# A change to a kernel

A Trainium2 kernel in Tile. Each change is traced through the code before it is run; then its result is given, and at the end why.

## The inputs

From the reference program:

~~~python
D_MODEL = 2048
BATCH = 1
SEQ = 256
DEPTH = 1
FOX_HEADS = 8
FOX_HD = 128
FOX_WIDTH = FOX_HEADS * FOX_HD
Q_BLOCK = 128
MLSTM_HEADS = 4
MLSTM_DQK = 128
MLSTM_DV = 256
MLSTM_QK_WIDTH = MLSTM_HEADS * MLSTM_DQK
MLSTM_V_WIDTH = MLSTM_HEADS * MLSTM_DV
MLSTM_CHUNK = 64
D_FF = 5632
CONV_W = 3
EPS = 1e-6
OFF_FQ = 0
OFF_FK = OFF_FQ + FOX_WIDTH
OFF_FV = OFF_FK + FOX_WIDTH
OFF_FF = OFF_FV + FOX_WIDTH
OFF_MQ = OFF_FF + FOX_HEADS
OFF_MK = OFF_MQ + MLSTM_QK_WIDTH
OFF_MV = OFF_MK + MLSTM_QK_WIDTH
OFF_MO = OFF_MV + MLSTM_V_WIDTH
OFF_MI = OFF_MO + MLSTM_V_WIDTH
OFF_MF = OFF_MI + MLSTM_HEADS
OFF_GA = OFF_MF + MLSTM_HEADS
OFF_GM = OFF_GA + D_MODEL
D_IN = OFF_GM + D_MODEL
kernel_name = "hybrid_fox_mlstm_convffn"
_drawn_inputs = setup_inputs
def setup_inputs(seed: int = 0) -> dict:
    key = jax.random.key(seed)
    ks = jax.random.split(key, 20)
    nrm = lambda k, shape, s: jax.random.normal(k, shape, jnp.float32) * s
    L = DEPTH
    return {
        "x": nrm(ks[0], (BATCH, SEQ, D_MODEL), 1.0),
        "norm1_g": 1.0 + nrm(ks[1], (L, D_MODEL), 0.1),
        "w_in": nrm(ks[2], (L, D_MODEL, D_IN), D_MODEL ** -0.5),
        "fox_f_bias": jnp.linspace(1.0, 4.0, FOX_HEADS, dtype=jnp.float32)[None] + nrm(ks[3], (L, FOX_HEADS), 0.1),
        "q_norm_g": 1.0 + nrm(ks[4], (L, FOX_HD), 0.1),
        "k_norm_g": 1.0 + nrm(ks[5], (L, FOX_HD), 0.1),
        "m_i_bias": nrm(ks[6], (L, MLSTM_HEADS), 0.1),
        "m_f_bias": jnp.linspace(3.0, 6.0, MLSTM_HEADS, dtype=jnp.float32)[None] + nrm(ks[7], (L, MLSTM_HEADS), 0.1),
        "m_norm_g": 1.0 + nrm(ks[8], (L, MLSTM_HEADS, MLSTM_DV), 0.1),
        "w_proj_a": nrm(ks[9], (L, FOX_WIDTH, D_MODEL), FOX_WIDTH ** -0.5),
        "w_proj_m": nrm(ks[10], (L, MLSTM_V_WIDTH, D_MODEL), MLSTM_V_WIDTH ** -0.5),
        "w_out": nrm(ks[11], (L, D_MODEL, D_MODEL), D_MODEL ** -0.5),
        "norm2_g": 1.0 + nrm(ks[12], (L, D_MODEL), 0.1),
        "w_up": nrm(ks[13], (L, D_MODEL, 2 * D_FF), D_MODEL ** -0.5),
        "conv_w": nrm(ks[14], (L, CONV_W, 2 * D_FF), CONV_W ** -0.5),
        "conv_b": nrm(ks[15], (L, 2 * D_FF), 0.02),
        "w_down": nrm(ks[16], (L, D_FF, D_MODEL), D_FF ** -0.5),
    }
def setup_inputs(seed=0):
    import zlib
    import numpy as np
    out = dict(_drawn_inputs(seed))
    spreads = {}
    factors = {'q_norm_g': 3.284, 'k_norm_g': 2.945, 'm_i_bias': 200.0, 'conv_b': 4.05}
    for name, (base, spread) in spreads.items():
        noise = np.random.default_rng([zlib.crc32(name.encode()), seed]).standard_normal(out[name].shape)
        drawn = base * np.exp(spread * noise) if base else spread * noise
        out[name] = __import__('jax').numpy.asarray(drawn.astype(out[name].dtype))
    for name, factor in factors.items():
        out[name] = (out[name] * factor).astype(out[name].dtype)
    return out
~~~

## The kernel

This version passes the check below.

~~~python
from contextlib import ExitStack, nullcontext
import numpy as np
import concourse.bass as bass
import concourse.tile as tile
from concourse import mybir
from concourse._compat import with_exitstack
from concourse.masks import make_causal_mask, make_identity, make_upper_triangular
F32 = mybir.dt.float32
F32R = mybir.dt.float32r
BF16 = mybir.dt.bfloat16
AF = mybir.ActivationFunctionType
ALU = mybir.AluOpType
AX = mybir.AxisListType
P = 128
D = 2048
S = 256
KD = D // P
FH, FD = 8, 128
MH, MDK, MDV = 4, 128, 256
FOXW = FH * FD
MW = MH * MDV
DFF = 5632
NF = DFF // P
EPS = 1e-6
BIG = 1e30
NG = 16
MOG = (348, 346, 346)
PLAIN = "p" * 8
G_PAIRS = "pSpSpSpp"
WO_PAIRS = "pSpSpppp"
Y_PAIRS = "p" + "Sp" * 10 + "p"
N_S = Y_PAIRS.count("S")
C_G1, C_G2, C_QG, C_KG, C_MG, C_CONV = 0, 16, 32, 33, 34, 42
CST = C_CONV + 2 * NF * 4
class Lazy:
    def __init__(self, f):
        self.f = f
    def __getitem__(self, i):
        return self.f(i)
@with_exitstack
def trunk(ctx: ExitStack, tc: tile.TileContext, a):
    nc = tc.nc
    const = ctx.enter_context(tc.tile_pool(name="const", bufs=1))
    wpool = ctx.enter_context(tc.tile_pool(name="wpool", bufs=3))
    big = ctx.enter_context(tc.tile_pool(name="big", bufs=1))
    work = ctx.enter_context(tc.tile_pool(name="work", bufs=2))
    dram = ctx.enter_context(tc.tile_pool(name="dram", bufs=1, space=bass.MemoryType.DRAM))
    psacc = ctx.enter_context(tc.tile_pool(name="psacc", bufs=4, space=bass.MemoryType.PSUM))
    psaux = ctx.enter_context(tc.tile_pool(name="psaux", bufs=4, space=bass.MemoryType.PSUM))
    def acc_tile(name):
        return psacc.tile([P, 512], F32, tag="acc", name=name)
    def aux_tile(name):
        return psaux.tile([P, 512], F32, tag="aux", name=name)
    def a8(name, shape, dtype=F32):
        return big.tile([P, *shape], dtype, tag="a8", bufs=15, name=name)
    def scratch(name, shape, tag="w2k", bufs=4):
        return work.tile(shape, F32, tag=tag, bufs=bufs, name=name)
    def junk_tile(n):
        return work.tile([P, 512], BF16, tag="junk", bufs=1, name="junk")[:, :n]
    def small(name, shape, bufs=4):
        return work.tile(shape, F32, tag=f"s_{name}", bufs=bufs, name=name)
    chunks, subs_of = [], []
    def add_chunk(ap, n, pieces=("whole", "whole")):
        subs_of.extend((len(chunks), i, kind) for i, kind in enumerate(pieces))
        chunks.append((ap, n, ap.tensor.name))
    def add_b(ap, n):
        for i in range(ap.shape[0]):
            add_chunk(ap[i], 4 * n)
    for i in range(8):
        add_chunk(a["w_mog0"][i], 2 * (MOG[0] + MOG[1]))
    add_b(a["w_mog1"], MOG[2])
    def add_pairs(ap, patterns):
        for i, kind in enumerate("".join(patterns)):
            pieces = ("b", "b21", "t13", "t24") if kind == "S" else ("whole", "whole")
            add_chunk(ap[i], 2048, pieces)
    for name in ("w_fox", "w_mqk", "w_mv"):
        add_b(a[name], 512)
    add_pairs(a["w_g"], [PLAIN] + [G_PAIRS] * 3)
    add_b(a["w_p"], 512)
    add_pairs(a["w_out"], [WO_PAIRS] * 2)
    n = len(subs_of)
    add_b(a["w_up"], 512)
    subs_of[n + 1], subs_of[n + 2] = subs_of[n + 2], subs_of[n + 1]
    add_pairs(a["w_dn"], [Y_PAIRS] * 2)
    raws, subs, s_tiles, last_of = {}, {}, {"of": None}, {}
    n_chunk = len(chunks)
    def load_chunk(i, part=None):
        if i >= n_chunk or (i in raws and part != 1):
            return
        src, n, _ = chunks[i]
        if i not in raws:
            raws[i] = wpool.tile([P, 2048], F32, tag="raw", bufs=3, name=f"raw{i}")
        c = slice(0, n) if part is None else slice(part * n // 2, (part + 1) * n // 2)
        nc.sync.dma_start(raws[i][:, c], src[:, c])
    def split_sub(j):
        if j >= len(subs_of) or j in subs:
            return
        i, s, kind = subs_of[j]
        load_chunk(i)
        if j < KD:
            put(hT[j][:, 0, :], hT[j][:, 1, :], xT[j], cst[:, C_G1 + j : C_G1 + j + 1])
        n = 512 if kind == "b21" else chunks[i][1] // 2
        raw, sums = raws[i], s_tiles.get("sums")
        if kind == "whole":
            src = raw[:, s * n : (s + 1) * n]
        elif kind == "b":
            src = raw[:, 512:1536]
            if s_tiles["of"] != chunks[i][2]:
                s_tiles["of"] = chunks[i][2]
                s_tiles["sums"] = a8(f"sums{i}", [2048])
            sums = s_tiles["sums"]
            with tc.issue_after(last_of["up"].ins) if "up" in last_of else nullcontext():
                nc.vector.tensor_tensor(
                    sums[:, :1024].rearrange("p (i c) -> p i c", i=2),
                    raw[:, :512].unsqueeze(1).to_broadcast([P, 2, 512]),
                    src.rearrange("p (i c) -> p i c", i=2), ALU.subtract,
                )
        elif kind == "b21":
            src = raw[:, 1536:]
            nc.vector.tensor_tensor(sums[:, 1024:1536], raw[:, 1024:1536], sums[:, :512], ALU.subtract)
        elif kind == "t13":
            src = sums[:, :1024]
            nc.vector.tensor_tensor(sums[:, 1536:], raw[:, 1536:], sums[:, 1024:1536], ALU.subtract)
        else:
            src = sums[:, 1024:]
        wh = wpool.tile([P, 1024], F32R, tag="wh", bufs=3, name=f"wh{j}")
        wl = wpool.tile([P, 1024], F32R, tag="wl", bufs=3, name=f"wl{j}")
        nc.scalar.activation(wh[:, :n], src, AF.Copy)
        nc.vector.tensor_tensor(wl[:, :n], src, wh[:, :n].bitcast(F32), ALU.subtract)
        subs[j] = (wh[:, :n], wl[:, :n])
    state = {"sub": 0}
    def next_sub(ahead=2):
        j = state["sub"]
        state["sub"] = j + 1
        i = subs_of[j][0]
        for c in range(i, i + 3):
            load_chunk(c)
        for q in range(j, j + ahead):
            split_sub(q)
        return subs.pop(j)
    tasks = []
    def run_tasks(n):
        for _ in range(min(n, len(tasks))):
            tasks.pop(0)()
    def put(hi, lo, src, scale=None):
        if scale is None:
            nc.scalar.activation(hi, src, AF.Copy)
            return nc.vector.tensor_tensor(lo, src, hi.bitcast(F32), ALU.subtract)
        else:
            nc.scalar.activation(hi, src, AF.Copy, scale=scale)
            nc.vector.scalar_tensor_tensor(
                out=lo, in0=src, scalar=scale, in1=hi.bitcast(F32), op0=ALU.mult, op1=ALU.subtract
            )
    def operand(name, n=KD):
        ts = [a8(f"{name}{i}", [4, 2, S], F32R) for i in range((n + 3) // 4)]
        return [ts[k // 4][:, k % 4] for k in range(n)], [
            ts[m // 2][:, 2 * (m % 2) : 2 * (m % 2) + 2] for m in range(n // 2)
        ]
    def put_pair(pair, src):
        return put(pair[:, :, 0, :], pair[:, :, 1, :], src.rearrange("p (k s) -> p k s", k=2))
    def put_sums(src, dst, keep):
        a11, a21, a12, a22 = (src[:, i * P : (i + 1) * P] for i in range(4))
        n = 4 if keep else 3
        sv = scratch("sv", [P, n * P])
        s2, s3, s4 = (sv[:, i * P : (i + 1) * P] for i in range(3))
        s1 = sv[:, 3 * P :] if keep else a21
        nc.vector.tensor_tensor(s3, a21, a11, ALU.subtract)
        nc.vector.tensor_tensor(s1, a21, a22, ALU.add)
        nc.vector.tensor_tensor(s2, s1, a11, ALU.subtract)
        nc.vector.tensor_tensor(s4, a12, s2, ALU.subtract)
        put(dst[0], dst[1], sv)
    def mm(out, lhsT, rhs, start, stop):
        nc.tensor.matmul(out, lhsT, rhs, start=start, stop=stop)
    def product_b(outs, act, k, wh, wl, first, last):
        for tok in range(2):
            t = slice(tok * P, (tok + 1) * P)
            for o, w in zip(outs[tok], wh):
                mm(o, act[k][:, 1, t], w, first, False)
            for o, w in zip(outs[tok], wh):
                mm(o, act[k][:, 0, t], w, False, False)
            for o, w in zip(outs[tok], wl):
                mm(o, act[k][:, 0, t], w, False, last)
    def block_b(name, act, n_k, n, k0=0, per_chunk=1, pool=acc_tile):
        outs = [[pool(f"{name}_{tok}")[:, :n]] for tok in range(2)]
        for k in range(0, n_k, 2):
            wh, wl = next_sub()
            for q in range(2):
                ws = slice(q * n, (q + 1) * n)
                product_b(
                    outs, act, k0 + k + q, [wh[:, ws]], [wl[:, ws]],
                    k + q == 0, k + q == n_k - 1,
                )
            if k % 4 == 2:
                run_tasks(per_chunk)
        return [o[0] for o in outs]
    def products_a(z, act, ks, wh, wl, first, last):
        for q, k in enumerate(ks):
            ws = slice(q * P, (q + 1) * P)
            mm(z, wh[:, ws], act[k].rearrange("p l s -> p (l s)"), first and q == 0, False)
            mm(z[:, :S], wl[:, ws], act[k][:, 0, :], False, last and q == len(ks) - 1)
    def half_a(z, act, s, tasks_per_sub=1):
        wh, wl = next_sub()
        products_a(z, act, range(8 * s, 8 * s + 8), wh, wl, s == 0, s == 1)
        run_tasks(tasks_per_sub)
    def block_a(name, act, pool=acc_tile):
        z = pool(name)
        for s in range(2):
            half_a(z, act, s)
        return z
    def s_block(name, pairs, s_ops, pattern, pools, dst, add=True, per_piece=0):
        q = [[pools[0](f"{name}q{tok}{h}") for h in range(2)] for tok in range(2)]
        ps, late, left = {}, [], pattern.count("S")
        n_s = left
        def prod(out, x, w, c, first, last):
            wh, wl = w[0][:, c * 512 : (c + 1) * 512], w[1][:, c * 512 : (c + 1) * 512]
            mm(out, x[1], wh, first, False)
            mm(out, x[0], wh, False, False)
            mm(out, x[0], wl, False, last)
        def piece():
            w = next_sub(3)
            for _ in range(min(2, len(late))):
                late.pop(0)()
            run_tasks(per_piece)
            return w
        def tt(o, x, y):
            late.append(lambda: nc.vector.tensor_tensor(o, x, y, ALU.add))
        for m, kind in enumerate(pattern):
            def op(i, tok):
                t = slice(tok * P, (tok + 1) * P)
                return pairs[m][:, i, 0, t], pairs[m][:, i, 1, t]
            if kind == "p":
                last = m == len(pattern) - 1
                ws = [piece(), piece()] if last else []
                todo = (
                    [(i, tok, h) for h in range(2) for tok in range(2) for i in range(2)] if last
                    else [(i, tok, h) for i in range(2) for h in range(2) for tok in range(2)]
                )
                for i, tok, h in todo:
                    if i == len(ws):
                        ws.append(piece())
                    prod(q[tok][h], op(i, tok), ws[i], 1 - h, m == 0 and i == 0, last and i == 1)
                continue
            first, last = left == n_s, left == 1
            left -= 1
            s1, s2, s3, s4 = s_ops[m]
            w = piece()
            if first:
                ps = {i: pools[1](f"{name}p{i}") for i in (1, 5, 7, 6)}
            prod(ps[1], op(0, 0), w, 0, first, last)
            prod(q[0][1], s4, w, 1, False, False)
            prod(q[0][0], op(1, 0), piece(), 0, False, False)
            w = piece()
            prod(ps[5], s1, w, 0, first, last)
            prod(ps[7], s3, w, 1, first, last)
            w = piece()
            prod(ps[6], s2, w, 0, first, last)
            prod(q[1][0], op(1, 1), w, 1, False, False)
            if not last:
                continue
            c11, c12, c21, c22 = (dst(tok, h) for tok in range(2) for h in range(2))
            u2 = scratch("u2", [P, 512])
            if add:
                u3 = scratch("u3", [P, 512])
                late.append(lambda: nc.scalar.activation(u2, ps[1], AF.Copy))
                tt(c11, c11, ps[1])
                tt(u2, u2, ps[6])
                tt(u3, u2, ps[7])
                tt(u2, u2, ps[5])
                tt(c21, c21, u3)
                tt(u3, u3, ps[5])
                tt(c12, c12, u2)
                tt(c22, c22, u3)
            else:
                late.append(lambda: nc.scalar.activation(c11, ps[1], AF.Copy))
                tt(u2, c11, ps[6])
                tt(c21, u2, ps[7])
                tt(c12, u2, ps[5])
                tt(c22, c21, ps[5])
        for f in late:
            f()
        return q
    def halves_added(z):
        t = scratch("sum", [P, S], tag="u1k", bufs=5)
        nc.scalar.activation(t, z[:, S:], AF.Copy)
        nc.vector.tensor_tensor(t, t, z[:, :S], ALU.add)
        return t
    cst = const.tile([P, CST], F32, name="cst")
    rows = const.tile([P, NG], F32, name="rows")
    nc.scalar.dma_start(cst[:, :C_CONV], a["cst"][:, :C_CONV])
    xts = [a8(f"xT{i}", [8, S]) for i in range(2)]
    xT = [xts[k // 8][:, k % 8] for k in range(KD)]
    hT, hT_pairs = operand("hT")
    def load_first(i):
        nc.sync.dma_start(
            xts[i // 4][:, 2 * (i % 4) : 2 * (i % 4) + 2, :], a["xT"][:, 2 * i : 2 * i + 2, :]
        )
        load_chunk(i, 0)
        load_chunk(i, 1)
    for i in range(4):
        load_first(i)
    warm = scratch("warm", [P, 512]).bitcast(BF16)[:, :512]
    nc.vector.memset(warm, 0.0)
    ps_warm = aux_tile("ps_warm")
    for _ in range(9):
        nc.tensor.matmul(ps_warm, warm[:, :P], warm, start=True, stop=True)
    first = small("first", [P, 1], 1)
    nc.vector.memset(first, 0.0)
    nc.scalar.activation(first, first, AF.Square)
    ident = const.tile([P, P], F32, name="ident")
    identb = const.tile([P, P], BF16, name="identb")
    upper = const.tile([P, P], F32, name="upper")
    ones = const.tile([P, P], F32, name="ones")
    mhalf = const.tile([P, 8], F32, name="mhalf")
    mask_qk = const.tile([P, P], BF16, name="mask_qk")
    mask_st = const.tile([P, P], BF16, name="mask_st")
    sel = const.tile([3 * 32, FH, P], BF16, name="sel")
    nFT = const.tile([3 * 32, S], BF16, name="nFT")
    MT = const.tile([3 * 32, S], BF16, name="MT")
    def when_there(x):
        return nc.gpsimd.tensor_copy(mhalf[:, :1], x[:, :1].bitcast(F32))
    def make_constants():
        nc.gpsimd.memset(mhalf, -0.5)
        make_identity(nc, ident)
        nc.gpsimd.memset(ones, 1.0)
        make_upper_triangular(nc, upper)
        make_identity(nc, identb)
        make_causal_mask(nc, mask_qk, mask_val=-BIG)
        nc.gpsimd.memset(mask_st, 0.0)
        nc.gpsimd.affine_select(
            out=mask_st, in_=mask_st, compare_op=ALU.is_ge, fill=BIG, base=0, pattern=[[1, P]],
            channel_multiplier=-1,
        )
        nc.gpsimd.memset(MT, 0.0)
        nc.gpsimd.memset(sel, 0.0)
        for i in range(3):
            nc.gpsimd.affine_select(
                out=sel, in_=sel, compare_op=ALU.not_equal, fill=1.0, base=-32 * i,
                pattern=[[-1, FH], [0, P]], channel_multiplier=1,
            )
    def bf16_parts(parts, rest):
        for i, p in enumerate(parts):
            nc.vector.tensor_copy(p, rest)
            if i < 2:
                nc.vector.tensor_tensor(rest, rest, p, ALU.subtract)
    def rsqrt_mean(out, ss, n, tmp):
        nc.vector.tensor_scalar(tmp, ss, 1.0 / n, EPS, ALU.mult, ALU.add)
        nc.gpsimd.tensor_tensor(out, tmp, mhalf[:, : out.shape[1]], ALU.pow)
    rb = const.tile([P, S], F32, name="rb")
    r1, r2 = const.tile([P, 2], F32, name="r1"), const.tile([P, 2], F32, name="r2")
    def add_squares(ss, x):
        nc.scalar.activation(junk_tile(512), x, AF.Square, accum_out=ss)
    def norm(r, ss, n):
        t, v = small("ss", [P, 2], 1), small("v", [P, 2], 1)
        nc.vector.tensor_reduce(t, ss, AX.X, ALU.add)
        rsqrt_mean(r, t, n, v)
    def as_rows(r):
        dg = scratch("dg", [P, S], tag="u1k", bufs=5)
        for tok in range(2):
            nc.vector.tensor_scalar_mul(dg[:, tok * P : (tok + 1) * P], ident, r[:, tok : tok + 1])
        ps = aux_tile("ps_rb")
        mm(ps[:, :S], ones, dg, True, True)
        nc.scalar.activation(rb, ps[:, :S], AF.Copy)
    og = a8("og", [2, MW])
    g16 = const.tile([P, 2, NG], F32, name="g16")
    def gate_evac(z, n, at, c0):
        for tok in range(2):
            r = r1[:, tok : tok + 1]
            if c0:
                nc.vector.scalar_tensor_tensor(
                    out=g16[:, tok, :], in0=z[tok][:, :NG], scalar=r, in1=rows, op0=ALU.mult,
                    op1=ALU.add,
                )
            nc.scalar.activation(og[:, tok, at : at + n - c0], z[tok][:, c0:n], AF.Sigmoid, scale=r)
    xt = [a8(f"xt{tok}", [D]) for tok in range(2)]
    ss1 = const.tile([P, 2, 4], F32, name="ss1")
    z = [[acc_tile(f"mog{c}_{tok}")[:, :n] for c, n in enumerate(MOG[:2])] for tok in range(2)]
    for k in range(KD):
        wh, wl = next_sub()
        for i in range(4, 8) if k == 0 else ():
            load_first(i)
        cols = [slice(0, MOG[0]), slice(MOG[0], MOG[0] + MOG[1])]
        product_b(z, hT, k, [wh[:, c] for c in cols], [wl[:, c] for c in cols], k == 0, k == KD - 1)
        if k == 5:
            with tc.issue_after(when_there(hT[6][:, 1, :]).ins):
                for tok in range(2):
                    nc.gpsimd.dma_start(xt[tok], a["x"][tok * P : (tok + 1) * P, :])
                make_constants()
        if k >= KD // 2:
            tok, q = divmod(k - KD // 2, 4)
            add_squares(ss1[:, tok, q : q + 1], xt[tok][:, q * 512 : (q + 1) * 512])
    nc.gpsimd.dma_start(rows, a["rows"].partition_broadcast(P))
    nc.gpsimd.dma_start(cst[:, C_CONV:], a["cst"][:, C_CONV:])
    tasks.extend([lambda: norm(r1, ss1, D), lambda: as_rows(r1)])
    z2 = block_b("mog2", hT, KD, MOG[2], pool=aux_tile)
    gate_evac([x[0] for x in z], MOG[0], 0, NG)
    gate_evac([x[1] for x in z], MOG[1], MOG[0] - NG, 0)
    gate_evac(z2, MOG[2], MOG[0] + MOG[1] - NG, 0)
    at4 = const.tile([P, 2, MH], F32, name="at4")
    em = const.tile([P, 2, MH], F32, name="em")
    logf = const.tile([P, 2, 12], F32, name="logf")
    Fs = const.tile([P, 2, 12], F32, name="Fs")
    aT, rowM = small("aT", [MH, S], 1), small("rowM", [MH, S], 1)
    def gates_a():
        x = g16[:, :, :12]
        e, u, l, c = (small(n, [P, 2, 12], 1) for n in ("ge", "gu", "gl", "gc"))
        nc.vector.scalar_tensor_tensor(
            out=c, in0=x, scalar=-1.0, in1=x, op0=ALU.mult, op1=ALU.min
        )
        nc.scalar.activation(e, c, AF.Exp)
        nc.vector.tensor_scalar_add(u, e, 1.0)
        nc.scalar.activation(l, u, AF.Ln)
        nc.vector.scalar_tensor_tensor(
            out=c, in0=u, scalar=-1.0, in1=e, op0=ALU.add, op1=ALU.subtract
        )
        nc.vector.reciprocal(u, u)
        nc.vector.tensor_tensor(c, c, u, ALU.mult)
        nc.vector.tensor_tensor(l, l, c, ALU.subtract)
        nc.vector.scalar_tensor_tensor(
            out=logf, in0=x, scalar=0.0, in1=l, op0=ALU.min, op1=ALU.subtract
        )
    def gates_b():
        ps = aux_tile("ps_F")
        mm(ps[:, 0:12], upper, logf[:, 0, :], True, True)
        mm(ps[:, 12:24], ones, logf[:, 0, :], True, False)
        mm(ps[:, 12:24], upper, logf[:, 1, :], False, True)
        nc.vector.tensor_copy(Fs.rearrange("p t c -> p (t c)"), ps[:, :24])
        nF, parts = small("nF", [P, 2, FH], 1), small("parts", [P, 2, 3, 32], 1)
        partb = work.tile([P, 3, 2, FH], BF16, tag="partb", bufs=1, name="partb")
        nc.vector.tensor_scalar_mul(nF, Fs[:, :, :FH], -1.0)
        bf16_parts([partb[:, i] for i in range(3)], nF)
        nc.gpsimd.memset(parts, 0.0)
        for i in range(3):
            nc.vector.tensor_copy(parts[:, :, i, :FH], partb[:, i])
        nc.vector.tensor_tensor(at4, g16[:, :, 12:16], Fs[:, :, FH:12], ALU.subtract)
        psn, psa = aux_tile("ps_nF"), aux_tile("ps_a")
        for tok in range(2):
            t = slice(tok * P, (tok + 1) * P)
            mm(psn[: 3 * 32, t], parts[:, tok].rearrange("p i h -> p (i h)"), ident, True, True)
            mm(psa[:MH, t], at4[:, tok, :], ident, True, True)
        nc.vector.tensor_copy(nFT, psn[: 3 * 32, :S])
        nc.vector.tensor_copy(aT, psa[:MH, :S])
        nc.vector.tensor_tensor_scan(rowM, aT, aT, 0.0, ALU.max, ALU.max)
    def gates_c():
        ps = aux_tile("ps_M")
        for tok in range(2):
            mm(ps[:, tok * MH : (tok + 1) * MH], rowM[:, tok * P : (tok + 1) * P],
               ident[:MH, :MH], True, True)
        bf16_parts([MT[32 * i : 32 * i + MH, :] for i in range(3)], rowM)
        m = small("m", [P, 2, MH], 1)
        nc.vector.tensor_tensor(
            m, Fs[:, :, FH:12], ps[:, : 2 * MH].rearrange("p (t h) -> p t h", h=MH), ALU.add
        )
        nc.scalar.activation(em, m, AF.Exp, scale=-1.0)
    tasks.extend([gates_a, gates_b, gates_c])
    qT, kT, fv = a8("qT", [FH, S]), a8("kT", [FH, S]), a8("fv", [2, FOXW])
    mqkT = a8("mqkT", [2, MH, S])
    mqT, mkT = mqkT[:, 0], mqkT[:, 1]
    mv = big.tile([P, 2, MH, MDV + 2], F32, tag="mv", name="mv")
    nc.gpsimd.memset(mv[:, :, :, MDV:], 1.0)
    def transpose4(src, name):
        ps = aux_tile(name)
        for i in range(4):
            nc.tensor.transpose(ps[:, i * P : (i + 1) * P], src[:, i * P : (i + 1) * P], ident)
        return ps.rearrange("p (i s) -> p i s", i=4)
    def qk_evac(z, dst, b, gcol, scale, name):
        for tok in range(2):
            r = r1[:, tok : tok + 1]
            ss, v, c = (small(n, [P, 4]) for n in ("qss", "qv", "qc"))
            for i in range(4):
                junk = junk_tile(P)
                nc.scalar.activation(
                    junk, z[tok][:, i * P : (i + 1) * P], AF.Square, scale=r,
                    accum_out=ss[:, i : i + 1],
                )
            rsqrt_mean(c, ss, FD, v)
            nc.vector.tensor_scalar_mul(c, c, r)
            qn = scratch("qn", [P, 512])
            nc.vector.tensor_tensor(
                qn.rearrange("p (i d) -> p i d", i=4), z[tok].rearrange("p (i d) -> p i d", i=4),
                c.unsqueeze(2).to_broadcast([P, 4, FD]), ALU.mult,
            )
            def finish(tok=tok, qn=qn):
                ps = transpose4(qn, f"ps_{name}{b}{tok}")
                g = cst[:, gcol : gcol + 1]
                out = dst[:, 4 * b : 4 * b + 4, tok * P : (tok + 1) * P]
                nc.vector.tensor_scalar(out, ps, g, scale, ALU.mult, ALU.mult)
            tasks.append(finish)
    for b in range(2):
        qk_evac(block_b(f"fq{b}", hT, KD, 512), qT, b, C_QG, FD**-0.5, "q")
    for b in range(2):
        qk_evac(block_b(f"fk{b}", hT, KD, 512), kT, b, C_KG, 1.0, "k")
    _, hN_pairs = operand("hN")
    g_sums = [m for m, kind in enumerate(G_PAIRS) if kind == "S"]
    g_ops = {}
    def whole(pair):
        v = scratch("gv", [P, 2, S])
        nc.vector.tensor_tensor(
            v, pair[:, :, 0, :].bitcast(F32), pair[:, :, 1, :].bitcast(F32), ALU.add
        )
        return v
    def normalised(m):
        v = whole(hT_pairs[m])
        nc.vector.tensor_tensor(v, v, rb.unsqueeze(1).to_broadcast([P, 2, S]), ALU.mult)
        put_pair(hN_pairs[m], v.rearrange("p k s -> p (k s)"))
    def gate_sums(m):
        i = g_sums.index(m)
        if i % 2 == 0:
            g_ops["tile"] = a8(f"gs{i}", [2, 2, 512], F32R)
        t, v = g_ops["tile"][:, i % 2], whole(hN_pairs[m])
        put_sums(v.rearrange("p k s -> p (k s)"), (t[:, 0], t[:, 1]), True)
        g_ops[m] = [
            (t[:, 0, c * P : (c + 1) * P], t[:, 1, c * P : (c + 1) * P]) for c in (3, 0, 1, 2)
        ]
    tasks.extend([lambda m=m: normalised(m) for m in range(KD // 2)])
    for b in range(2):
        z = block_b(f"fv{b}", hT, KD, 512)
        for tok in range(2):
            nc.scalar.activation(
                fv[:, tok, b * 512 : (b + 1) * 512], z[tok], AF.Copy, scale=r1[:, tok : tok + 1]
            )
    am, _ = operand("am")
    live = {}
    def fox0(h):
        ps = aux_tile(f"ps_s{h}")
        for q0, n, o in ((0, P, 0), (P, S, P)):
            out = ps[:, o : o + n]
            mm(out, qT[:, h, q0 : q0 + P], kT[:, h, :n], True, False)
            mm(out, sel[:, h, :], nFT[:, :n], False, False)
            mm(ps[:, o + q0 : o + q0 + P], identb, mask_qk, False, True)
        live["s", h] = ps
    def fox1(h):
        ps = live.pop(("s", h))
        p = scratch("p", [P, 512])
        nm, sm = small("nm", [P, 2]), small("sm", [P, 2])
        for i, sl in enumerate((slice(0, P), slice(P, P + S))):
            nc.vector.tensor_reduce(nm[:, i : i + 1], ps[:, sl], AX.X, ALU.max, negate=True)
            nc.scalar.activation(
                p[:, sl], ps[:, sl], AF.Exp, bias=nm[:, i : i + 1], accum_out=sm[:, i : i + 1]
            )
        nc.vector.reciprocal(sm, sm)
        for i, sl in enumerate((slice(0, P), slice(P, P + S))):
            nc.vector.tensor_scalar_mul(p[:, sl], p[:, sl], sm[:, i : i + 1])
        live["p", h] = p
    def fox2(h):
        p = live.pop(("p", h))
        ps = aux_tile(f"ps_t{h}")
        for i in range(3):
            nc.tensor.transpose(ps[:, i * P : (i + 1) * P], p[:, i * P : (i + 1) * P], ident)
        pT = scratch("pT", [P, 512])
        nc.vector.tensor_copy(pT[:, P : 2 * P], ps[:, P : 2 * P])
        nc.vector.tensor_copy(pT[:, 0:P], ps[:, 0:P])
        nc.vector.tensor_copy(pT[:, 2 * P : 3 * P], ps[:, 2 * P : 3 * P])
        live["pT", h] = pT
    def fox3(h):
        pT = live.pop(("pT", h))
        ps = aux_tile(f"ps_o{h}")
        e = slice(h * FD, (h + 1) * FD)
        mm(ps[:, :S], fv[:, 0, e], pT[:, :S], True, False)
        mm(ps[:, P:S], fv[:, 1, e], pT[:, S : S + P], False, True)
        put(am[h][:, 0, :], am[h][:, 1, :], ps[:, :S])
    def pipelined(stages, n):
        for t in range(n + len(stages) - 1):
            for i in range(len(stages) - 1, -1, -1):
                if 0 <= t - i < n:
                    tasks.append(lambda f=stages[i], h=t - i: f(h))
    pipelined((fox0, fox1, fox2, fox3), FH)
    for dst, scale, name in ((mqT, MDK**-0.5, "mq"), (mkT, 1.0, "mk")):
        for h in range(MH):
            t = halves_added(block_a(f"{name}{h}", hT))
            nc.vector.scalar_tensor_tensor(
                out=dst[:, h, :], in0=t, scalar=scale, in1=rb, op0=ALU.mult, op1=ALU.mult
            )
    for b in range(2):
        z = block_b(f"mv{b}", hT, KD, 512, per_chunk=2)
        for tok in range(2):
            nc.scalar.activation(
                mv[:, tok, 2 * b : 2 * b + 2, :MDV],
                z[tok].rearrange("p (h e) -> p h e", h=2), AF.Copy, scale=r1[:, tok : tok + 1],
            )
    def ml0(h):
        ps, pm = aux_tile(f"ps_ks{h}"), aux_tile(f"ps_km{h}")
        for s0, n, o in ((0, S, 0), (P, P, S)):
            mm(ps[:, o : o + n], mkT[:, h, s0 : s0 + P], mqT[:, h, s0 : s0 + n], True, True)
            mm(pm[:, o : o + n], sel[:, h, :], MT[:, s0 : s0 + n], True, False)
            mm(pm[:, o : o + P], identb, mask_st, False, True)
        live["ks", h] = (ps, pm)
    def ml1(h):
        ps, pm = live.pop(("ks", h))
        w = scratch("wt", [P, 512])
        for i, sl in enumerate((slice(0, S), slice(S, S + P))):
            nc.scalar.activation(
                w[:, sl], pm[:, sl], AF.Exp, bias=at4[:, i, h : h + 1], scale=-1.0
            )
        nc.vector.tensor_tensor(w[:, : S + P], w[:, : S + P], ps[:, : S + P], ALU.mult)
        live["wt", h] = w
    def ml2(h):
        w = live.pop(("wt", h))
        n = MDV + 2
        out = [aux_tile(f"ps_n{h}{tok}") for tok in range(2)]
        mm(out[0][:, :n], w[:, :P], mv[:, 0, h, :], True, True)
        mm(out[1][:, :n], w[:, P:S], mv[:, 0, h, :], True, False)
        mm(out[1][:, :n], w[:, S : S + P], mv[:, 1, h, :], False, True)
        live["n", h] = out
    def ml3(h):
        out = live.pop(("n", h))
        dn, ss, v, c = (small(n, [P, 2]) for n in ("dn", "nss", "nv", "nc"))
        mo = scratch("mo", [P, 512])
        for tok in range(2):
            t = slice(tok, tok + 1)
            den = out[tok][:, MDV : MDV + 1]
            nc.vector.tensor_copy(v[:, t], den)
        nc.vector.scalar_tensor_tensor(
            out=dn, in0=v, scalar=-1.0, in1=v, op0=ALU.mult, op1=ALU.max
        )
        nc.vector.tensor_tensor(dn, dn, em[:, :, h], ALU.max)
        nc.vector.reciprocal(dn, dn)
        for tok in range(2):
            t = slice(tok, tok + 1)
            junk = junk_tile(MDV)
            nc.scalar.activation(
                junk, out[tok][:, :MDV], AF.Square, scale=dn[:, t], accum_out=ss[:, t]
            )
        rsqrt_mean(c, ss, MDV, v)
        nc.vector.tensor_tensor(c, c, dn, ALU.mult)
        for tok in range(2):
            nc.vector.scalar_tensor_tensor(
                out=mo[:, tok * MDV : (tok + 1) * MDV], in0=out[tok][:, :MDV],
                scalar=c[:, tok : tok + 1], in1=og[:, tok, h * MDV : (h + 1) * MDV],
                op0=ALU.mult, op1=ALU.mult,
            )
        live["mo", h] = mo
    def ml4(h):
        mo = live.pop(("mo", h))
        ps = aux_tile(f"ps_mt{h}")
        for tok in range(2):
            for i in range(2):
                nc.tensor.transpose(
                    ps[:, i * S + tok * P : i * S + (tok + 1) * P],
                    mo[:, tok * MDV + i * P : tok * MDV + (i + 1) * P], ident,
                )
        for i in range(2):
            c, k = C_MG + 2 * h + i, FH + 2 * h + i
            put(am[k][:, 0, :], am[k][:, 1, :], ps[:, i * S : (i + 1) * S], cst[:, c : c + 1])
    pipelined((ml0, ml1, ml2, ml3, ml4), MH)
    tasks.extend([lambda m=m: gate_sums(m) for m in g_sums])
    gates = []
    for b in range(4):
        gt = a8(f"gate{b}", [2, 1024])
        pools = (acc_tile, aux_tile) if b % 2 == 0 else (aux_tile, acc_tile)
        dst = lambda tok, h, gt=gt: gt[:, tok, h * 512 : (h + 1) * 512]
        q = s_block(f"g{b}", hN_pairs, g_ops, G_PAIRS if b else PLAIN, pools, dst, False, 2)
        if b == 0:
            run_tasks(len(tasks))
        for h in range(2):
            for tok in range(2):
                v, z = dst(tok, h), q[tok][h]
                if b:
                    nc.vector.tensor_tensor(v, v, z, ALU.add)
                nc.scalar.activation(v, v if b else z, AF.Sigmoid)
        gates.append(gt)
    mT, mT_pairs = operand("mT")
    wo_sums = [m for m, kind in enumerate(WO_PAIRS) if kind == "S"]
    wo_tile = a8("ws", [len(wo_sums), 2, 3 * P], F32R)
    wo_ops = {}
    def merged_pair(m, ms):
        ps = (aux_tile if m < 6 else acc_tile)(f"ps_m{m}")
        for i in range(2):
            for tok in range(2):
                c = (2 * m + i) % 4 * P
                nc.tensor.transpose(
                    ps[:, i * S + tok * P : i * S + (tok + 1) * P], ms[tok][:, c : c + P], ident
                )
        if m not in wo_sums:
            put_pair(mT_pairs[m], ps)
            return
        v = scratch("mv", [P, 512])
        nc.scalar.activation(v, ps, AF.Copy)
        t = wo_tile[:, wo_sums.index(m)]
        put_sums(v, (t[:, 0], t[:, 1]), False)
        put_pair(mT_pairs[m], v)
        wo_ops[m] = [(mT_pairs[m][:, 0, 0, P:], mT_pairs[m][:, 0, 1, P:])] + [
            (t[:, 0, c * P : (c + 1) * P], t[:, 1, c * P : (c + 1) * P]) for c in range(3)
        ]
    for b in range(4):
        if b % 2 == 0:
            mg = a8(f"mg{b}", [2, 2, 512])
        ms = [mg[:, b % 2, tok] for tok in range(2)]
        c = slice(b % 2 * 512, (b % 2 + 1) * 512)
        for g in range(2):
            z = block_b(f"p{g}{b}", am, 8, 512, k0=8 * g)
            for tok in range(2):
                gt = gates[2 * g + b // 2][:, tok, c]
                if g == 0:
                    nc.vector.tensor_tensor(ms[tok], z[tok], gt, ALU.mult)
                else:
                    t = scratch("mt", [P, 512])
                    nc.vector.tensor_tensor(t, z[tok], gt, ALU.mult)
                    nc.vector.tensor_tensor(ms[tok], ms[tok], t, ALU.add)
        tasks.extend([lambda m=m, ms=ms: merged_pair(m, ms) for m in (2 * b, 2 * b + 1)])
    x2 = [a8(f"x2{tok}", [D]) for tok in range(2)]
    xs = dram.tile([P, 2, D], F32, name="xs")
    for tok in range(2):
        nc.gpsimd.dma_start(x2[tok], a["x"][tok * P : (tok + 1) * P, :])
    h2, _ = operand("h2")
    ss2 = const.tile([P, 2, 4], F32, name="ss2")
    def transposed(k):
        ps = (aux_tile if k < KD // 2 else acc_tile)(f"ps_h{k}")
        for i in range(2):
            for tok in range(2):
                nc.tensor.transpose(
                    ps[:, i * S + tok * P : i * S + (tok + 1) * P],
                    x2[tok][:, (k + i) * P : (k + i + 1) * P], ident,
                )
        for i in range(2):
            c = C_G2 + k + i
            put(h2[k + i][:, 0, :], h2[k + i][:, 1, :], ps[:, i * S : (i + 1) * S], cst[:, c : c + 1])
    for b in range(2):
        pools = (aux_tile, acc_tile) if b == 0 else (acc_tile, aux_tile)
        dst = lambda tok, h, b=b: x2[tok][:, b * 1024 + h * 512 : b * 1024 + (h + 1) * 512]
        if b == 1:
            late_tasks = list(tasks)
            tasks.clear()
        q = s_block(f"wo{b}", mT_pairs, wo_ops, WO_PAIRS, pools, dst, True, 1 - b)
        if b == 1:
            for f in late_tasks:
                f()
        for h in range(2):
            for tok in range(2):
                v = dst(tok, h)
                nc.vector.tensor_tensor(v, v, q[tok][h], ALU.add)
                add_squares(ss2[:, tok, 2 * b + h : 2 * b + h + 1], v)
        for tok in range(2):
            c = slice(b * 1024, (b + 1) * 1024)
            nc.gpsimd.dma_start(xs[:, tok, c], x2[tok][:, c])
        tasks.extend([lambda k=k: transposed(k) for k in range(8 * b, 8 * b + 8, 2)])
    g_tiles, g_pairs = operand("ghl", NF)
    s_dram = dram.tile([P, N_S * 6 * P], F32R, name="s_dram")
    ubuf = [const.tile([P, S + 2], F32, name=f"u{i}") for i in range(3)]
    for u in ubuf:
        nc.gpsimd.memset(u[:, :2], 0.0)
    def up_evac(f, z):
        u = ubuf[f % 3]
        t = halves_added(z)
        nc.vector.tensor_tensor(u[:, 2:], t, rb, ALU.mult)
        w = [cst[:, C_CONV + 4 * f + i : C_CONV + 4 * f + i + 1] for i in range(4)]
        t = scratch("t", [P, S], tag="u1k", bufs=5)
        nc.scalar.activation(t, u[:, 2:], AF.Identity, scale=w[2], bias=w[3])
        for i in (1, 0):
            nc.vector.scalar_tensor_tensor(
                out=t, in0=u[:, i : i + S], scalar=w[i], in1=t, op0=ALU.mult, op1=ALU.add
            )
        return t
    ups = [aux_tile(f"up{i}") for i in range(2)]
    half_a(ups[0], h2, 0, 2)
    tasks.extend([lambda: norm(r2, ss2, D), lambda: as_rows(r2)])
    half_a(ups[1], h2, 0, 2)
    half_a(ups[0], h2, 1)
    half_a(ups[1], h2, 1)
    n_s = 0
    for j in range(NF):
        for i in range(2):
            z = ups[i] if j == 0 else block_a(f"up{2 * j + i}", h2, aux_tile)
            t = up_evac(2 * j + i, z)
            if i == 0:
                sg = scratch("sg", [P, S], tag="u1k", bufs=5)
                nc.scalar.activation(sg, t, AF.Silu)
        if j % 2 == 0:
            gv = scratch("gv", [P, 512])
        nc.vector.tensor_tensor(gv[:, (j % 2) * S : (j % 2 + 1) * S], sg, t, ALU.mult)
        if j % 2 == 0:
            continue
        m = j // 2
        if Y_PAIRS[m] == "S":
            se = big.tile([P, 2, 3 * P], F32R, tag="mv", name=f"se{m}")
            put_sums(gv, (se[:, 0], se[:, 1]), False)
            nc.gpsimd.dma_start(
                s_dram[:, n_s * 6 * P : (n_s + 1) * 6 * P], se.rearrange("p l c -> p (l c)")
            )
            n_s += 1
        last_of["up"] = put_pair(g_pairs[m], gv)
    s_pos = [m for m, kind in enumerate(Y_PAIRS) if kind == "S"]
    ring = []
    def load_sums():
        i = len(ring) % (N_S // 2) * 12 * P
        if len(ring) < N_S:
            ring.append(a8(f"s_ops{len(ring)}", [12 * P], F32R))
            nc.gpsimd.dma_start(ring[-1], s_dram[:, i : i + 12 * P])
    def sums_of(b, m):
        g, (r, i) = g_pairs[m], divmod(s_pos.index(m) + b * N_S, 2)
        if i == 0:
            load_sums()
        at = [ring[r][:, q * P : (q + 1) * P] for q in range(6 * i, 6 * i + 6)]
        return [(g[:, 0, 0, P:], g[:, 0, 1, P:])] + [(at[c], at[3 + c]) for c in range(3)]
    for _ in range(2):
        load_sums()
    for b in range(2):
        pools = (acc_tile, aux_tile) if b == 0 else (aux_tile, acc_tile)
        xr = big.tile([P, 2, 1024], F32, tag="mv", name=f"xr{b}")
        c0 = b * 1024
        nc.gpsimd.dma_start(xr, xs[:, :, c0 : c0 + 1024])
        dst = lambda tok, h, xr=xr: xr[:, tok, h * 512 : (h + 1) * 512]
        y_ops = Lazy(lambda m, b=b: sums_of(b, m))
        q = s_block(f"y{b}", g_pairs, y_ops, Y_PAIRS, pools, dst)
        for h in range(2):
            for tok in range(2):
                v = dst(tok, h)
                nc.vector.tensor_tensor(v, v, q[tok][h], ALU.add)
                c = c0 + h * 512
                nc.sync.dma_start(a["out"][tok * P : (tok + 1) * P, c : c + 512], v)
def _blocks(w, n, kt=4):
    k, cols = w.shape
    w = w.reshape(k // (kt * P), kt, P, cols // n, n).transpose(3, 0, 2, 1, 4)
    return np.ascontiguousarray(w).reshape(-1, P, kt * n)
def _pairs(w):
    k, n = w.shape
    w = w.reshape(k // (2 * P), 2, P, n // 1024, 2, 512)[:, :, :, :, ::-1]
    return np.ascontiguousarray(w.transpose(3, 0, 2, 1, 4, 5)).reshape(-1, P, 2048)
def _layout(i):
    w_in = np.asarray(i["w_in"])[0]
    o = np.cumsum([0, FOXW, FOXW, FOXW, FH, MH * MDK, MH * MDK, MW, MW, MH, MH, D, D])
    part = [w_in[:, o[n] : o[n + 1]] for n in range(12)]
    fq, fk, fv, ff, mq, mk, mv, mo, mi, mf, ga, gm = part
    mog = np.concatenate([ff, mf, mi, mo], axis=1)
    x = np.asarray(i["x"])[0]
    kp = lambda v: np.asarray(v).reshape(-1, P).T
    w_up = np.asarray(i["w_up"])[0]
    halves = lambda w: np.stack(
        [w[..., :DFF].reshape(*w.shape[:-1], NF, P), w[..., DFF:].reshape(*w.shape[:-1], NF, P)],
        axis=-2,
    ).reshape(*w.shape[:-1], 2 * DFF)
    conv = np.concatenate([np.asarray(i["conv_w"])[0], np.asarray(i["conv_b"])], axis=0)
    conv = halves(conv).reshape(4, 2 * NF, P).transpose(2, 1, 0).reshape(P, -1)
    cst = np.concatenate(
        [kp(i["norm1_g"]), kp(i["norm2_g"]), kp(i["q_norm_g"]), kp(i["k_norm_g"]),
         kp(i["m_norm_g"]), conv], axis=1
    )
    rows = np.concatenate(
        [np.asarray(i[n]).reshape(1, -1) for n in ("fox_f_bias", "m_f_bias", "m_i_bias")],
        axis=1,
    )
    return {
        "x": x,
        "xT": x.reshape(S, KD, P).transpose(2, 1, 0),
        "cst": cst,
        "rows": rows,
        "w_mog0": _blocks(mog[:, : MOG[0] + MOG[1]], MOG[0] + MOG[1], kt=2),
        "w_mog1": _blocks(mog[:, MOG[0] + MOG[1] :], MOG[2]),
        "w_fox": _blocks(np.concatenate([fq, fk, fv], axis=1), 512),
        "w_mqk": _blocks(np.concatenate([mq, mk], axis=1), P, kt=KD),
        "w_mv": _blocks(mv, 512),
        "w_g": _pairs(np.concatenate([ga, gm], axis=1)),
        "w_p": _blocks(np.concatenate([i["w_proj_a"][0], i["w_proj_m"][0]], axis=0), 512),
        "w_out": _pairs(np.asarray(i["w_out"])[0]),
        "w_up": _blocks(halves(w_up), P, kt=KD),
        "w_dn": _pairs(np.asarray(i["w_down"])[0]),
    }
def kernel(**inputs):
    import concourse.bacc as bacc
    from concourse.bass_utils import run_bass_kernel_spmd
    nc = bacc.Bacc("TRN2", target_bir_lowering=False, num_devices=1)
    arrays, aps = {}, {}
    for name, v in _layout(inputs).items():
        v = np.ascontiguousarray(v)
        arrays[f"in_{name}"] = v
        aps[name] = nc.dram_tensor(
            f"in_{name}", v.shape, mybir.dt.from_np(v.dtype), kind="ExternalInput"
        ).ap()
    aps["out"] = nc.dram_tensor("out_y", (S, D), F32, kind="ExternalOutput").ap()
    with tile.TileContext(nc) as tc:
        trunk(tc, aps)
    r = run_bass_kernel_spmd(nc, [arrays], core_ids=[0])
    return np.ascontiguousarray(r.results[0]["out_y"]).reshape(1, S, D)
~~~

## The check

Each version is built for the chip and then run in the instruction-level simulator with its race detector on. The run must end, and the outputs must be finite and agree with the reference within bounds. A version can fail by a data race, a semaphore race, a deadlock, NaN or inf, wrong values, a read of memory that it has not written, or a refusal by the build. The simulator fills memory that was never written with NaN and refuses most reads of bytes that still belong to an earlier tile. Tile gives a tile its slot at its first write; tiles of one tag take their slots in the order in which the code first writes them, while other ready work may be reordered; a deadlock over slots is found when the kernel is built.

## Change 1, to the kernel above

~~~diff
--- before.py
+++ after.py
@@ -345,7 +345,7 @@
     def rsqrt_mean(out, ss, n, tmp):
         nc.vector.tensor_scalar(tmp, ss, 1.0 / n, EPS, ALU.mult, ALU.add)
         nc.gpsimd.tensor_tensor(out, tmp, mhalf[:, : out.shape[1]], ALU.pow)
-    rb = const.tile([P, S], F32, name="rb")
+    rb, rb2 = (const.tile([P, S], F32, name=n) for n in ("rb", "rb2"))
     r1, r2 = const.tile([P, 2], F32, name="r1"), const.tile([P, 2], F32, name="r2")
     def add_squares(ss, x):
         nc.scalar.activation(junk_tile(512), x, AF.Square, accum_out=ss)
@@ -353,13 +353,15 @@
         t, v = small("ss", [P, 2], 1), small("v", [P, 2], 1)
         nc.vector.tensor_reduce(t, ss, AX.X, ALU.add)
         rsqrt_mean(r, t, n, v)
-    def as_rows(r):
+    def as_diagonals(r):
         dg = scratch("dg", [P, S], tag="u1k", bufs=5)
         for tok in range(2):
             nc.vector.tensor_scalar_mul(dg[:, tok * P : (tok + 1) * P], ident, r[:, tok : tok + 1])
+        return dg
+    def as_rows(dg, out):
         ps = aux_tile("ps_rb")
         mm(ps[:, :S], ones, dg, True, True)
-        nc.scalar.activation(rb, ps[:, :S], AF.Copy)
+        nc.scalar.activation(out, ps[:, :S], AF.Copy)
     og = a8("og", [2, MW])
     g16 = const.tile([P, 2, NG], F32, name="g16")
     def gate_evac(z, n, at, c0):
@@ -390,7 +392,7 @@
             add_squares(ss1[:, tok, q : q + 1], xt[tok][:, q * 512 : (q + 1) * 512])
     nc.gpsimd.dma_start(rows, a["rows"].partition_broadcast(P))
     nc.gpsimd.dma_start(cst[:, C_CONV:], a["cst"][:, C_CONV:])
-    tasks.extend([lambda: norm(r1, ss1, D), lambda: as_rows(r1)])
+    tasks.extend([lambda: norm(r1, ss1, D), lambda: as_rows(as_diagonals(r1), rb)])
     z2 = block_b("mog2", hT, KD, MOG[2], pool=aux_tile)
     gate_evac([x[0] for x in z], MOG[0], 0, NG)
     gate_evac([x[1] for x in z], MOG[1], MOG[0] - NG, 0)
@@ -741,7 +743,7 @@
     def up_evac(f, z):
         u = ubuf[f % 3]
         t = halves_added(z)
-        nc.vector.tensor_tensor(u[:, 2:], t, rb, ALU.mult)
+        nc.vector.tensor_tensor(u[:, 2:], t, rb if f < 2 else rb2, ALU.mult)
         w = [cst[:, C_CONV + 4 * f + i : C_CONV + 4 * f + i + 1] for i in range(4)]
         t = scratch("t", [P, S], tag="u1k", bufs=5)
         nc.scalar.activation(t, u[:, 2:], AF.Identity, scale=w[2], bias=w[3])
@@ -752,7 +754,11 @@
         return t
     ups = [aux_tile(f"up{i}") for i in range(2)]
     half_a(ups[0], h2, 0, 2)
-    tasks.extend([lambda: norm(r2, ss2, D), lambda: as_rows(r2)])
+    def rows_2(out):
+        if "dg2" not in live:
+            live["dg2"] = as_diagonals(r2)
+        as_rows(live["dg2"], out)
+    tasks.extend([lambda: norm(r2, ss2, D), lambda: rows_2(rb), lambda: rows_2(rb2)])
     half_a(ups[1], h2, 0, 2)
     half_a(ups[0], h2, 1)
     half_a(ups[1], h2, 1)
~~~

### Trace

1. The hunks in order.
 - Hunk 1 adds `rb2`, a const tile of [128, 256] F32, 1024 bytes per partition.
 - Hunk 2 splits `as_rows` into `as_diagonals` (tag `u1k`, 5 slots) and `as_rows(dg, out)` (one `aux` PSUM tile, one matmul, one ScalarE copy).
 - Hunk 3 rewrites the `r1` call.
 - Hunk 4 makes `up_evac` read `rb` for f < 2 and `rb2` otherwise.
 - Hunk 5 adds `rows_2`, the entry `live["dg2"]` and a third task.

2. Does `rb2` get its own bytes in a pool with `bufs=1`? Both tiles come from one expression, but each is given `name=n`. The three `ubuf` tiles, also built in one comprehension of the same pool with separate names, must hold distinct history columns at once. The explicit names therefore separate `rb` and `rb2`.

3. Does it fit? Bytes per partition, padded to 32:
 - const: cst 1600, rows 64, ident 512, identb 256, upper 512, ones 512, mhalf 32, masks 512, sel 2048, nFT 512, MT 512, rb 1024, rb2 1024, r1 and r2 64, g16 128, ss1 32, at4 32, em 32, logf 96, Fs 96, ss2 32, ubuf 3 × 1056 = 3168. Sum 12800.
 - wpool: raw 24576, wh 12288, wl 12288. Sum 49152.
 - big: 15 × 8192 = 122880, and `mv` 2·4·258·4 = 8256.
 - work: w2k 8192, u1k 5120, junk 1024, aT and rowM 2048, ge/gu/gl/gc 384, nF 64, parts 768, partb 96, m 32, first 32, ss and v 64, qss/qv/qc 384, nm and sm 256, dn/nss/nv/nc 512. Sum 18976.

 The total is 212064. The Trainium skill's SBUF page gives 224 KiB less a 16 KiB descriptor scratch, about 208 KiB, or 212992 bytes. That leaves 928 bytes. The sum fits, though any small allocation of the builder itself is not printed and has to come out of those bytes.

4. Hunk 3: `as_rows(as_diagonals(r1), rb)` builds both diagonals, multiplies by `ones` and copies into `rb`. This is the old sequence with the same operands. No other caller of the one-argument form is left.

5. When do the three new tasks run? Block `wo1` ends by adding `transposed` for k = 8, 10, 12, 14. `half_a(ups[0], h2, 0, 2)` takes 8 and 10. The list is then [12, 14, norm, rows_2(rb), rows_2(rb2)].
 - `half_a(ups[1], h2, 0, 2)` takes 12 and 14, so `h2` 8 to 15 is traced before any second half reads it.
 - `half_a(ups[0], h2, 1)` takes `norm`, which writes `r2`.
 - `half_a(ups[1], h2, 1)` takes `rows_2(rb)`: it makes the diagonals from `r2` and writes `rb`.
 - j = 0: `up_evac(0)` and `up_evac(1)` read `rb`, already holding the second norm.
 - j = 1, i = 0: `block_a("up2")` calls `half_a` with s = 0, whose `run_tasks(1)` takes `rows_2(rb2)`. Only after the s = 1 half does `up_evac(2)` read `rb2`.

 For f = 2 the write precedes the read in the code, and Tile turns that into a dependency. The last, f = 87, reads the same `rb2`; nothing rewrites it.

6. Are the values the same? `ones` times the diagonal matrix gives r2[s] on every partition; both matmuls use the same `ones` and the same `dg`. `rb2` equals the new `rb`. `live` exists since the fox stages, and its other keys are tuples, so `"dg2"` meets none of them.

7. Overwriting `rb`: the earlier readers are `normalised` and the mq/mk evacuations. They are all traced before `rows_2(rb)`, so Tile orders that write behind their reads, as a WAR edge on the same tile.

8. `dg2` now lives until its second matmul. Can tag `u1k` lock up? First writes after it: sum0, t0, sg0, sum1, t1. These with `dg2` make six tiles for five slots. t1 therefore needs some slot back.
 - sum0 is read only by the `u[:, 2:]` multiply and frees after it, giving t1 a slot from the free pool.
 - Under the stricter assumption of strict rotation, t1 would wait for `dg2`, hence for the second matmul. In code order that matmul stands behind the up2 first-half products on TensorE, and those need `wh`/`wl` splits, raw loads and an `aux` slot. None reads t1 or anything derived from it. The splits are independent ScalarE and VectorE work that need not sit behind t1, since slots are given at scheduling time and ready work may go ahead.

 No cycle exists on either assumption.

9. `aux` slots, four of them: up0, up1, ps_rb, up2, then the second ps_rb. Under strict rotation the fifth needs up0 back. up0 is last read by the copy and add in `halves_added`, whose only new storage is sum0, the second `u1k` tile after `dg2`; the slots of earlier `u1k` users such as the first `dg` have no pending readers. So up0 is released without either row copy. Under strict rotation up3 next takes up1's slot, whose readers write sum1, the fifth tile. That closes as well.

10. PSUM sharing: the second `ps_rb` is its own tile and two live tiles never share a bank, so its `start=True` clears no bits of the half-finished up2 accumulation, which resumes with `first` false. The skill's PSUM page confines that clear to the bank written.

11. Legality: `ones` and `dg` are F32 SBUF operands of 128 partitions, output 256 columns, well under one bank. The copy is ScalarE reading PSUM and writing F32 SBUF. In `up_evac`, VectorE reads `t` and `rb2`, both starting at partition 0.

12. Weighing: no fault was found. The riskiest new access is the second read of `dg2` after other `u1k` tiles are written. It closes on `mm(ps[:, :S], ones, dg, True, True)` being a traced accessor of that tile, so its release waits for it. The tight spot is space, with under 928 bytes in hand. The forecast is a pass.

Verdict before the run: it passes the check (chance of passing: 88 in 100).

### Result

The version passed the check. It also gave the right result on a Trainium2 chip.

## Why change 1 passed

A near version read memory that it had not written, or went out of bounds:

~~~text
RuntimeError: Attempt to read data for sbuf tensor rb2_126 (id: 31) accessed memory that's uninitialized
~~~

From that version to this one:

~~~diff
--- before.py
+++ after.py
@@ -744,5 +744,5 @@
         u = ubuf[f % 3]
         t = halves_added(z)
-        nc.vector.tensor_tensor(u[:, 2:], t, rb if f % 2 == 0 else rb2, ALU.mult)
+        nc.vector.tensor_tensor(u[:, 2:], t, rb if f < 2 else rb2, ALU.mult)
         w = [cst[:, C_CONV + 4 * f + i : C_CONV + 4 * f + i + 1] for i in range(4)]
         t = scratch("t", [P, S], tag="u1k", bufs=5)
~~~

`rb2` gets its value late: the task `lambda: rows_2(rb2)` is third in `tasks.extend([lambda: norm(r2, ss2, D), lambda: rows_2(rb), lambda: rows_2(rb2)])`. The second halves of `ups[0]` and `ups[1]` pop one task each, `norm` and `rows_2(rb)`. `rows_2(rb2)` therefore runs inside the first half of `up2`, when j = 1, after `up_evac(0)` and `up_evac(1)` have been issued. Those two must not read `rb2`.

The line that keeps this right is `rb if f < 2 else rb2`: f = 0 and 1 read `rb`, and f = 2 is issued after the `rb2` copy. The near version chose by `f % 2`, so f = 1 took `rb2` while nothing had yet been issued to write it. Its message names `rb2` as uninitialized and the differing line is the only one, so f = 1, whose read of `rb2` is the only one issued before the write, is the reader; the message itself does not give the instruction.

The deciding rule is Tile's tracking of earlier accesses: a read gets a dependency on a write only if that write is already issued, so a read issued before its writer gets no wait for it.

The trace in hindsight. Step 5 decided it, following the task list and finding that `rows_2(rb2)` runs before `up_evac(2)`.

False words:
- Step 2, "distinct history columns at once": `u[:, :2]` is set to zero in all three `ubuf` tiles, and later writes go to `u[:, 2:]`.
- Step 8, "read only by the `u[:, 2:]` multiply": the add in `halves_added` reads sum0 too. It stands earlier, so the release still follows the multiply.
- Step 9, "the second `u1k` tile after `dg2`": sum0 is the first one after `dg2`, as step 8 lists it, and the second only when `dg2` is counted. The conclusion does not change.

Step 3 recounts to 212064 bytes, leaving 928. The builder's own allocations were unseen, and steps 2 and 8 leaned on slot and name handling. The build and run settle that space suffices and that no slot deadlock arises.

To carry over. When a buffer is filled by a deferred task in a list popped at fixed points, find the pop that issues the fill and check that every read selecting that buffer, the first loop trips above all, is issued after it.
